# A change to a kernel

A Trainium2 kernel in raw Bass. Each change is traced through the code before it is run; then its result is given, and at the end why.

## The inputs

From the reference program:

~~~python
D_MODEL = 1024
BATCH = 1
SEQ = 512
DEPTH = 1
ATTN_HEADS = 8
ATTN_HEAD_DIM = 64
ATTN_WIDTH = ATTN_HEADS * ATTN_HEAD_DIM
IDX_HEADS = 8
IDX_DIM = 64
TOPK_MAX = 256
Q_BLOCK = 128
REL_BUCKETS = 32
REL_MAX_DISTANCE = 128
RWKV_HEADS = 8
RWKV_HEAD_DIM = 64
RWKV_WIDTH = RWKV_HEADS * RWKV_HEAD_DIM
DECAY_LORA = 64
AAA_LORA = 64
GATE_LORA = 160
FFN_HIDDEN = ((8 * D_MODEL + 3 * 256 - 1) // (3 * 256)) * 256
RMS_EPS = 1e-6
GN_EPS = 64e-5
ATTN_SPLITS = (ATTN_WIDTH, ATTN_WIDTH, ATTN_WIDTH, IDX_HEADS * IDX_DIM, IDX_DIM, IDX_HEADS)
RWKV_SPLITS = (RWKV_WIDTH, RWKV_WIDTH, RWKV_WIDTH, DECAY_LORA, AAA_LORA, GATE_LORA)
ATTN_IN = sum(ATTN_SPLITS)
RWKV_IN = sum(RWKV_SPLITS)
GATE_IN = 2 * D_MODEL
IN_WIDTH = ATTN_IN + RWKV_IN + GATE_IN
_first_inputs = first_inputs
_narrow_inputs = first_inputs
CHUNK = 64
D_RNN = 1280
RNN_HEADS = 20
RNN_HEAD_DIM = D_RNN // RNN_HEADS
CONV_WIDTH = 4
LRU_C = 8.0
D_SGU = 1024
SGU_GROUPS = 8
SGU_BLOCK = 128
N_BRANCH = 2
def setup_inputs(seed=0):
    out = dict(first_inputs(seed))
    for name, value in second_inputs(seed + 1).items():
        if name != "x":
            out[name + "_2"] = value
    for name, value in third_inputs(seed + 2).items():
        if name != "x":
            out[name + "_3"] = value
    return out
def setup_inputs(seed=0):
    import zlib
    import numpy as np
    out = dict(_drawn_inputs(seed))
    spreads = {}
    factors = {'norm_mix_g_2': 2.677,
     'lru_lambda_2': 82.104,
     'a_log_3': 2.977,
     'g_norm_mlp_3': 2.869,
     'conv_w_2': 26.448,
     'conv_b_2': 55.36,
     'lru_w_a_2': 29.344,
     'lru_b_a_2': 64.0,
     'lru_w_x_2': 25.672,
     'lru_b_x_2': 64.0,
     'w_branch_a_2': 8.0}
    for name, (base, spread) in spreads.items():
        noise = np.random.default_rng([zlib.crc32(name.encode()), seed]).standard_normal(out[name].shape)
        drawn = base * np.exp(spread * noise) if base else spread * noise
        out[name] = __import__('jax').numpy.asarray(drawn.astype(out[name].dtype))
    for name, factor in factors.items():
        out[name] = (out[name] * factor).astype(out[name].dtype)
    return out
~~~

## The kernel

This version passes the check below. Parts that the changes do not touch are left out, as marked.

~~~python
from contextlib import ExitStack
import numpy as np
import concourse.bass as bass
from concourse import mybir
F32 = mybir.dt.float32
F32R = mybir.dt.float32r
ALU = mybir.AluOpType
ACT = mybir.ActivationFunctionType
P = 128
T = 512
NT = T // P
D = 1024
DC = D // P
HD = 64
# ... lines 15 to 92 left out
    def up(self, sem):
        self.made[sem.name] = self.made.get(sem.name, 0) + 1
        return 1
    def own(self, sem):
        return self.made[sem.name]
    def next(self, sem, k=1):
        self.seen[sem.name] = self.seen.get(sem.name, 0) + k
        return self.seen[sem.name]
def program(nc, a, out):
    ctx = ExitStack()
    with ctx:
# ... lines 104 to 118 left out
        work = ctx.enter_context(nc.sbuf_tensor("work", [P, NW * T], F32))
        work_r = [nc.alloc_sbuf_tensor_at(f"work_r{g}", [P, min(GROUP, NW - g * GROUP) * T], F32R,
                                          offset=work_at + g * GROUP * T * 4) for g in range(-(-NW // GROUP))]
        bank = [ctx.enter_context(nc.psum_tensor(f"bank{i}", [P, T], F32)) for i in range(8)]
        sems = {}
        def S(name):
            if name not in sems:
                sems[name] = ctx.enter_context(nc.semaphore(name))
            return sems[name]
        psum_for = {"act": S("psum_for_act"), "dve": S("psum_for_dve"),
                    "act_beside": S("beside_for_act"), "dve_beside": S("beside_for_dve")}
        evac_by = {"act": S("evac_by_act"), "dve": S("evac_by_dve"),
                   "act_beside": S("beside_by_act"), "dve_beside": S("beside_by_dve")}
        landed = [S(f"slab_landed_{i}") for i in range(RING)]
        def W(i, n=1):
            if i >= NW:
                g, k = divmod(i - NW, DC)
                return (x_raw if g else xh_plain)[:, k:k + n, :].rearrange("p c t -> p (c t)")
            return work[:, i * T:(i + n) * T]
# ... lines 138 to 150 left out
        def V(name, i=0):
            at = VEC[name][0] + i
            return vec[:, at:at + 1]
# ... lines 154 to 161 left out
        pair = C("pair")
# ... lines 163 to 194 left out
        HIGH_2 = list(range(29, 29 + RC + 8))
# ... lines 196 to 205 left out
        entries = {
            "in_a": (32, "mix1", list(range(40, 48)), list(range(48, 56)), (56, 57, 58)),
            "up1_0": (0, "ffn1", list(range(32, 40)), [50, 51, 52, 53, 54, 55, 60, 61], (48, 49, 58)),
            "in_b": (0, "mix2", list(range(24, 32)), list(range(32, 40)), (40, 41, 42)),
            "up2_0": (0, "ffn2", list(range(37, 45)), [24, 25, 26, 27, 28, 45, 46, 47], (48, 49, 58)),
            "in_m": (0, None, list(range(40, 48)), list(range(48, 56)), (56, 57, 58)),
            "up3_0": (0, "ffn3", list(range(26, 34)), list(range(40, 48)), (48, 49, 50)),
            "end": (0, None, None, None, (48, 49, 50)),
        }
        TWICE = (59, 60, 61)
        IN_ATTENTION, IN_SEQUENCE, IN_MLSTM, IN_GLA, IN_LEVEL, IN_STATE = 4, 0, 6, 1, 0, 8
# ... lines 217 to 223 stand in the diff
        SHIFT_FROM = 16
        GLA_STEPS = [(h, half) for h in range(4) for half in (256, 128, 64, 32, 16, 8, 4, 2, 1, 0)]
        WEIGHTS = (32, 45)
        ROW, ROW_WORK = 58, 59
        VALUES = (60, 61, 16, 17)
        handed_at = {}
# ... lines 230 to 234 left out
        def _(pe):
            n = Count()
            handed = {"act": 0, "dve": 0, "act_beside": 0, "dve_beside": 0}
# ... lines 238 to 240 left out
            def hand(b, who):
                handed[who] += 1
                last[b] = (evac_by[who], handed[who])
                return 1
            def mark(stage):
                handed_at[stage] = dict(handed)
# ... lines 247 to 253 left out
            def dense(stage, n_slabs, kc, moving, whos, ready):
                handed_at[stage] = dict(handed)
# ... lines 256 to 259 left out
                def some(i, count, first):
                    for j in range(count):
# ... lines 262 to 266 left out
                        else:
                            pe.wait_ge(evac_by[who_of[j]], hand0[who_of[j]] + rank[j] + 1 +
# ... lines 269 to 286 left out
                for g in range(n_slabs):
                    w = who_of[g % RING]
                    handed[w] += 1
                    last[g % RING] = (evac_by[w], handed[w])
# ... lines 291 to 312 left out
            def merge(name, nb, high, low, n_tiles):
                layout = merge_slabs[name]
                mark(name)
# ... lines 316 to 360 left out
            def sum_tiles(tiles, b, who, lhsT, ready=None):
                if last[b]:
                    pe.wait_ge(*last[b])
                for k, t in enumerate(tiles):
                    if ready is not None:
                        pe.wait_ge(ready, n.next(ready))
                    ins = pe.matmul(bank[b][:, :], lhsT, t, start=(k == 0), stop=(k == len(tiles) - 1))
                ins.then_inc(psum_for[who], hand(b, who))
                return last[b]
# ... lines 370 to 516 left out
            steps = [(i, h) for i in range(NT) for h in range(8)]
            def logits(g):
                i, h = steps[g]
# ... lines 520 to 525 left out
            for p in range(A_ALONE, 32):
                if p == 31:
                    mark("attention")
# ... lines 529 to 532 left out
                if p in A_SUMS:
                    c = 2 * A_SUMS.index(p)
                    for e in range(2):
                        sum_tiles([W(48 + c + e)], 4 + e, "act", pair, S("qk_square"))
                if p in A_FLIPS:
                    if p == A_FLIPS[0]:
                        pe.wait_ge(S("table_back"), n.next(S("table_back"), 16))
                    c = 2 * A_FLIPS.index(p)
                    flips((c, c + 1))
                    if p == A_FLIPS[-1]:
                        mark("flipped")
                if p in A_VALUES:
                    if p == A_VALUES[0]:
                        pe.wait_ge(S("qk_normed"), n.next(S("qk_normed"), 8))
                    for e in range(2):
                        t = 2 * A_VALUES.index(p) + e
                        turn([(W(8 + c)[:, t * P:(t + 1) * P], c * P) for c in range(4)], 4 + e, "act")
                if p in A_SCORES:
                    if p == A_SCORES[0]:
                        pe.wait_ge(*last[A_TILES.index(31) % RING])
                        turn([(W(31)[:, t * P:(t + 1) * P], t * P) for t in range(NT)], 4, "dve")
                    g = 2 * A_SCORES.index(p)
                    for e in range(2):
                        index_score(1 + (g + e) // 8, (g + e) % 8)
            def turn_probs(g):
                i, h = steps[g]
                pe.wait_ge(S("probs_ready"), n.next(S("probs_ready")))
                turned[g] = turn([(W(57 + g % 2)[:, s * P:(s + 1) * P], s * P) for s in range(i + 1)], 6, "act")
            def values(g):
                i, h = steps[g]
                r = slice(HD * (h % 2), HD * (h % 2) + HD)
                pe.wait_ge(*turned[g])
                if last[7]:
                    pe.wait_ge(*last[7])
                for s in range(i + 1):
# ... lines 568 to 605 stand in the diff
            pe.wait_ge(S("operands_ready_2"), n.next(S("operands_ready_2")))
            ar = W(0, 8).rearrange("p (c n s t) -> p c n s t", c=4, n=NT, s=2)
            half = [slice(0, HD), slice(HD, P)]
            pairs = [(c, par) for c in range(4) for par in range(2)]
            cols = lambda c, par: slice((2 * c + par) * HD, (2 * c + par + 1) * HD)
            turned_at, inverse_at = {}, {}
            def masked_products(ch, heads):
# ... lines 613 to 621 left out
                if 7 in heads:
                    mark(f"products{ch}")
            def turn_operands(ch):
                cs = slice(ch * P, (ch + 1) * P)
                turned_at[ch] = [turn([(W(src + c)[:, cs], c * P) for c in range(4)], b, "act_beside")
# ... lines 627 to 645 left out
            def inverse_times(ch):
# ... lines 647 to 655 left out
                ins.then_inc(psum_for["act_beside"], hand(2, "act_beside"))
            def outputs(ch):
# ... lines 658 to 665 left out
                for c, par in pairs:
                    ins = pe.matmul(at(c, par), W(30)[:, cols(c, par)],
                                    W(PRODUCTS[ch % 2] + 2 * c + par)[:, 3 * P:4 * P], start=False, stop=(c == 3))
                    if c == 3:
                        ins.then_inc(psum_for["act_beside"], hand(par, "act_beside"))
# ... lines 671 to 698 left out
            mark("groupnorm")
            for c in range(4):
                if last[4 + c % 2]:
                    pe.wait_ge(*last[4 + c % 2])
                pe.matmul(bank[4 + c % 2][:, :], pair, W(58 + c), start=True, stop=True)\
                    .then_inc(psum_for["dve"], hand(4 + c % 2, "dve"))
            for c in range(4):
                sum_tiles([W(40 + c)], 6 + c % 2, "act", pair, S("y_square"))
# ... lines 707 to 734 left out
            pe.wait_ge(evac_by["act"], handed["act"])
# ... lines 736 to 1007 left out
        def _(act):
# ... lines 1009 to 1012 left out
            def high_part(s, i=0):
                slot = s % RING
                act.wait_ge(landed[slot], i * 16 + 16 * (s // RING + 1))
                act.copy(slab_high[:, slot, :], slab[:, slot, :]).then_inc(S("slab_high"), 1)
# ... lines 1017 to 1038 left out
            def send_gate():
# ... lines 1040 to 1046 left out
                act.copy(staging[:, s, :], bank[t % 4][:, :]).then_inc(S("gate_out"), 1)
# ... lines 1048 to 1059 left out
            def copy_tiles(stage, total, dst, fn=None):
                base = tiles(stage)
                def evacuate(i, b):
                    act.wait_ge(psum_for["act"], i * RING + (base + b + 1))
                    if fn is None:
                        act.copy(dyn(dst, i * RING + b), bank[b][:, :]).then_inc(evac, 1)
# ... lines 1066 to 1075 left out
            def x_tile(stage, c, sem, value):
# ... lines 1077 to 1088 left out
                if high:
                    act.wait_ge(S("raw_gained"), n.next(S("raw_gained")))
                    act.copy(WR(high[c]), W(low[c])).then_inc(S("raw_high"), n.up(S("raw_high")))
# ... lines 1092 to 1098 left out
            def norm(stage):
# ... lines 1100 to 1118 left out
                if entries[stage][2]:
                    for c in range(DC):
                        act.wait_ge(S("xn_raw"), n.next(S("xn_raw")))
                        act.copy(xh[:, c, :], x_raw[:, c, :]).then_inc(S("xn_high"), n.up(S("xn_high")))
                        if c in (3, 7):
                            high_next()
            def relu_up(stage, k):
                if stage in entries:
                    for t in range(RING):
                        act.wait_ge(evac_by["dve"], handed_at[f"{stage}_entry"]["dve"] + t + 1)
# ... lines 1129 to 1141 left out
            def silu_up(stage, k):
                if stage in entries:
                    for q in range(2):
                        act.wait_ge(evac_by["dve"], handed_at[f"{stage}_entry"]["dve"] + 2 * q + 1)
# ... lines 1146 to 1177 left out
            eps[1e-6], eps[64e-6], eps[64e-5], eps["one"], eps["kk"] = SM(300), SM(301), SM(302), SM(303), SM(304)
            def x_high(c):
                _, _, high, low, _ = entries["in_a"]
                act.wait_ge(S("raw_gained"), n.next(S("raw_gained")))
                act.copy(WR(high[c]), W(low[c])).then_inc(S("raw_high"), n.up(S("raw_high")))
# ... lines 1183 to 1202 left out
            act.wait_ge(evac_by["dve"], handed_at["in_a_entry"]["dve"] + RING)
            def bias_table():
                for o, b, w in ((W(57), 6, T), (W(58), 7, P)):
                    act.wait_ge(psum_for["act"], n.next(psum_for["act"]))
                    act.copy(o[0:8, 0:w], bank[b][0:8, 0:w]).then_inc(evac, n.up(evac))
# ... lines 1208 to 1216 left out
            for p in range(A_ALONE, 32):
                high_next()
                act.wait_ge(psum_for["act"], n.next(psum_for["act"]))
                act.copy(W(A_TILES[p]), bank[p % RING][:, :]).then_inc(evac, n.up(evac))
# ... lines 1221 to 1229 left out
                if p in A_SUMS:
                    c = 2 * A_SUMS.index(p)
                    for e in range(2):
                        bias, scale = (eps[6.4e-05], 1.0) if c < 4 else (eps[1e-06], 1.0 / HD)
                        act.wait_ge(psum_for["act"], n.next(psum_for["act"]))
                        act.activation(W(48 + c + e), bank[4 + e][:, :], ACT.Ln, bias=bias, scale=scale)\
# ... lines 1236 to 1241 left out
                if p in A_FLIPS:
                    for e in range(2):
                        act.wait_ge(psum_for["act"], n.next(psum_for["act"]))
                        act.copy(W(40 + 2 * A_FLIPS.index(p) + e), bank[6 + e][:, :]).then_inc(evac, n.up(evac))
                if p in A_VALUES:
                    if p == A_VALUES[0]:
                        act.wait_ge(S("qk_normed"), n.next(S("qk_normed"), 8))
                    for e in range(2):
                        act.wait_ge(psum_for["act"], n.next(psum_for["act"]))
                        act.copy(W(48 + 2 * A_VALUES.index(p) + e), bank[4 + e][:, :]).then_inc(evac, n.up(evac))
                if p in A_SCORES:
                    for e in range(2):
                        index_relu(2 * A_SCORES.index(p) + e)
            steps = [(i, h) for i in range(NT) for h in range(8)]
            act.wait_ge(S("relu_used"), n.next(S("relu_used"), 2))
            def exps(g):
                i, h = steps[g]
                b = g % 2
                act.wait_ge(S("logits_ready"), n.next(S("logits_ready")))
                act.activation(W(57 + b)[:, 0:(i + 1) * P], W(57 + b)[:, 0:(i + 1) * P], ACT.Exp, bias=SM(200 + b),
# ... lines 1262 to 1264 left out
            def turned(g):
                i, h = steps[g]
                act.wait_ge(psum_for["act"], n.next(psum_for["act"]))
                act.copy(W(59 + g % 2)[:, 0:(i + 1) * P], bank[6][:, 0:(i + 1) * P]).then_inc(evac, n.up(evac))
                act.wait_ge(evac, n.own(evac))
            def valued(g):
                i, h = steps[g]
                r = slice(HD * (h % 2), HD * (h % 2) + HD)
                act.wait_ge(psum_for["act"], n.next(psum_for["act"]))
                act.copy(W(32 + h // 2)[r, i * P:(i + 1) * P], bank[7][r, 0:P]).then_inc(evac, n.up(evac))
            def key_squares():
                for c in range(4):
# ... lines 1277 to 1317 stand in the diff
                act.activation(SM(4 * c, 4), w3(44 + c)[:, :, 63], ACT.Exp, scale=-EXPM05).then_inc(chain, n.up(chain))
                act.wait_ge(chain, n.own(chain))
                act.activation(W(40 + c), W(40 + c), ACT.Exp, scale=-EXPM05)\
                    .then_inc(S("decays_ready"), n.up(S("decays_ready")))
                act.activation(W(44 + c), W(48 + c), ACT.Exp, scale=-EXPM05)\
                    .then_inc(S("decays_ready"), n.up(S("decays_ready")))
                act.wait_ge(S("decays_ready"), n.own(S("decays_ready")))
# ... lines 1325 to 1330 stand in the diff
                    act.copy(o[0:HD], at[0:HD, :, 0:HD]).then_inc(S("blocks_packed"), n.up(S("blocks_packed")))
                    act.copy(o[HD:P], at[HD:P, :, HD:P]).then_inc(S("blocks_packed"), n.up(S("blocks_packed")))
            two = lambda hf: slice(hf * 256, (hf + 1) * 256)
            def start_copies(x, first):
                for hf in range(2):
                    act.wait_ge(psum_for["act"], n.next(psum_for["act"]))
                    act.copy(W(x)[:, two(hf)], bank[first + hf][:, 0:256]).then_inc(evac, n.up(evac))
            def level_copies(lv, tt):
                r = slice(HD if lv == 6 else 0, P)
                for hf in range(2):
                    act.wait_ge(psum_for["act"], n.next(psum_for["act"]))
                    act.copy(W(tt)[r, two(hf)], bank[4 + hf][r, 0:256]).then_inc(evac, n.up(evac))
            def whole_copies(xT, whole):
                for r in (slice(0, HD), slice(HD, P)):
# ... lines 1345 to 1351 stand in the diff
                pack_blocks([W3(PRODUCTS[ch % 2], 8)[:, :, 0:P]], PACKED[ch % 2], 8)
                start_copies(LEVEL_X[ch % 2], 6)
            def inverse_times():
                act.wait_ge(for_beside, n.next(for_beside))
                act.mul(W(56), bank[2][:, :], -1.0).then_inc(by_beside, n.up(by_beside))
            def outputs(ch):
                for par in range(2):
                    r = slice(HD * par, HD * par + HD)
                    act.wait_ge(for_beside, n.next(for_beside))
                    act.copy(yv[r, :, ch * P:(ch + 1) * P], bank[par][r, :].rearrange("p (c t) -> p c t", c=4))\
                        .then_inc(by_beside, n.up(by_beside))
            def branch_highs(tiles_, high, low):
                for c in tiles_:
                    act.copy(WR(high[c]), W(low + c)).then_inc(S("branch_high"), n.up(S("branch_high")))
# ... lines 1366 to 1372 left out
            for ch in range(NT):
# ... lines 1374 to 1383 left out
                for dst, b in ((28, 0), (29, 1), (30, 2)):
                    act.wait_ge(for_beside, n.next(for_beside))
                    act.copy(W(dst), bank[b][:, :]).then_inc(by_beside, n.up(by_beside))
# ... lines 1387 to 1391 left out
            act.wait_ge(by_beside, n.own(by_beside))
            gates_back(1, 8, a["x"])
            for c in range(4):
                act.wait_ge(evac_by["dve"], handed_at["groupnorm"]["dve"] + c + 1)
                act.activation(W(40 + c), W(58 + c), ACT.Square).then_inc(S("y_square"), n.up(S("y_square")))
            for c in range(4):
                act.wait_ge(psum_for["act"], n.next(psum_for["act"]))
                act.activation(W(44 + c), bank[6 + c % 2][:, :], ACT.Ln, bias=eps[0.00064], scale=1.0 / HD)\
# ... lines 1400 to 1404 left out
            def merge(name, block_no, sg, high, low, n_branch, x_from, merged):
# ... lines 1406 to 1410 left out
                elif block_no == 2:
# ... lines 1412 to 1416 left out
                for j in range(DC):
# ... lines 1418 to 1420 left out
                    if j + 1 < DC:
                        if j:
                            act.wait_ge(evac_by["dve"], handed_at[name]["dve"] + nb * j)
# ... lines 1424 to 1426 left out
                    act.activation(W(sg + nb * (j % 2), nb), W(sg + nb * (j % 2), nb), ACT.Sigmoid)\
                        .then_inc(S("sigmoids_ready"), n.up(S("sigmoids_ready")))
                    if j:
                        act.wait_ge(S("merged_ready"), n.next(S("merged_ready")))
                        act.copy(xh[:, j - 1, :], W(merged + j - 1))\
                            .then_inc(S("merged_high"), n.up(S("merged_high")))
                act.wait_ge(S("merged_ready"), n.next(S("merged_ready")))
                act.copy(xh[:, DC - 1, :], W(merged + DC - 1))\
# ... lines 1435 to 1437 left out
            for q in range(2):
                act.wait_ge(evac_by["dve"], handed_at["in_b_entry"]["dve"] + 2 * q + 2)
# ... lines 1440 to 1455 left out
            for c in range(RC):
                act.wait_ge(psum_for["act"], n.next(psum_for["act"]))
                act.activation(W(31 + c), bank[4][:, :], ACT.Sigmoid, bias=V("ba", c)).then_inc(evac, n.up(evac))
                act.wait_ge(psum_for["act"], n.next(psum_for["act"]))
                act.activation(W(c), bank[5][:, :], ACT.Sigmoid, bias=V("bx", c)).then_inc(evac, n.up(evac))
            act.wait_ge(evac, n.own(evac))
            act.wait_ge(S("softplus_ready"), n.next(S("softplus_ready")))
            for c in range(RC):
                act.activation(W(41 + c), W(31 + c), ACT.Tanh, scale=SM(20 + c)).then_inc(chain, n.up(chain))
# ... lines 1465 to 1496 left out
            act.activation(W(45), bank[5][:, :], ACT.Ln, bias=eps[1e-06], scale=1.0 / D).then_inc(evac, n.up(evac))
# ... lines 1498 to 1501 left out
            for t in range(NT):
                for hf in range(2):
                    act.wait_ge(psum_for["act"], n.next(psum_for["act"]))
                    act.copy(W(37 + 2 * t + hf), bank[6 + hf][:, :]).then_inc(evac, n.up(evac))
# ... lines 1506 to 1517 left out
            for t in range(18 - RING):
# ... lines 1519 to 1522 left out
                act.copy(W(12 + t if t < 6 else t - 6), bank[t % RING][:, :]).then_inc(evac, 1)
# ... lines 1524 to 1526 left out
            act.wait_ge(evac_by["dve"], handed_at["in_m_entry"]["dve"] + RING)
            act.activation(W(18)[0:4, :], W(16)[0:4, :], ACT.Identity, bias=V("bi")[0:4]).then_inc(chain, n.up(chain))
            act.activation(W(19)[0:4, :], W(17)[0:4, :], ACT.Identity, bias=V("bf")[0:4]).then_inc(chain, n.up(chain))
# ... lines 1530 to 1537 left out
            for c in range(4):
                act.activation(W(12 + c), W(12 + c), ACT.Sigmoid).then_inc(chain, n.up(chain))
            act.wait_ge(psum_for["act"], n.next(psum_for["act"]))
            act.copy(SM(100, 16), bank[4][:, 0:16]).then_inc(evac, n.up(evac))
            act.wait_ge(evac, n.own(evac))
            for t in range(NT):
                act.wait_ge(psum_for["act"], n.next(psum_for["act"]))
                act.copy(W(25 + t), bank[4 + t % 2][:, :]).then_inc(evac, n.up(evac))
# ... lines 1546 to 1556 left out
            def floor_copy(h):
                act.wait_ge(psum_for["act"], n.next(psum_for["act"]))
                act.copy(W(FLOOR[h % 2]), bank[6][:, :]).then_inc(evac, n.up(evac))
                act.wait_ge(evac, n.own(evac))
            def rates():
                act.activation(W(17)[32:36, :], W(17)[32:36, :], ACT.Sigmoid)\
                    .then_inc(S("beta_ready"), n.up(S("beta_ready")))
                act.wait_ge(S("beta_ready"), n.own(S("beta_ready")))
            def decays():
# ... lines 1566 to 1572 left out
                act.activation(SM(60)[32:36], V("alog")[32:36], ACT.Exp).then_inc(chain, n.up(chain))
# ... lines 1574 to 1612 left out
            act.activation(W(18, 4), W(18, 4), ACT.Ln, bias=eps["one"]).then_inc(S("lf_parts"), n.up(S("lf_parts")))
# ... lines 1614 to 1616 left out
            for t in range(NT):
                act.wait_ge(psum_for["act"], n.next(psum_for["act"]))
                act.copy(W(22 + t), bank[6 + t % 2][:, :]).then_inc(evac, n.up(evac))
# ... lines 1620 to 1625 left out
            def head_square(h):
                act.wait_ge(psum_for["act"], n.next(psum_for["act"]))
                act.copy(W(37 + h), bank[7][:, :]).then_inc(evac, n.up(evac))
# ... lines 1629 to 1650 left out
            act.activation(W(37, 4), W(37, 4), ACT.Ln, bias=eps[1e-06], scale=1.0 / P).then_inc(chain, n.up(chain))
# ... lines 1652 to 1663 left out
            for c in range(8):
                act.wait_ge(psum_for["act"], n.next(psum_for["act"]))
                act.activation(W(c), bank[4 + c % 2][:, :], ACT.Ln, bias=eps[1e-06]).then_inc(evac, n.up(evac))
# ... lines 1667 to 1670 left out
            for t in range(16 - FIRST_D):
# ... lines 1672 to 1674 left out
                act.copy(W(FIRST_D + t), bank[t % RING][:, :]).then_inc(evac, 1)
# ... lines 1676 to 1687 left out
            for t in range(NT):
                act.wait_ge(psum_for["act"], n.next(psum_for["act"]))
                act.copy(W(VALUES[t]), bank[4 + t % 2][:, :]).then_inc(evac, n.up(evac))
            early[1] = (32 + EARLY_M + EARLY_L) * DC + sum(IN_GDN)
            send_gates(0, early[1] // DC)
            for t in range(NT):
                act.wait_ge(psum_for["act"], n.next(psum_for["act"]))
                act.copy(W(18 + t), bank[4 + t % 2][:, :]).then_inc(evac, n.up(evac))
# ... lines 1696 to 1707 left out
            for ch in range(NT):
                act.wait_ge(psum_for["act"], n.next(psum_for["act"]))
                act.copy(W(40), bank[5][:, :]).then_inc(evac, n.up(evac))
# ... lines 1711 to 1731 left out
        def _(dve):
# ... lines 1733 to 1832 left out
            def split_hidden(p, h0, i, per, b, first=0):
# ... lines 1834 to 1838 left out
                dve.tensor_tensor(low, raw, plain(high), ALU.subtract).then_inc(S("hidden_split"), 1)
# ... lines 1840 to 1858 left out
            def squared_up(stage, p, k):
# ... lines 1860 to 1864 left out
                a0, h0 = handed_at[stage]["act"], hidden[0]
                low = W3(hidden_at(p)[1], 8)
                s0 = n.made.get(S("hidden_square").name, 0)
                with dve.Fori(0, k // RING) as i:
                    for b in range(RING):
                        dve.wait_ge(evac_by["act"], i * RING + (a0 + b + 1))
# ... lines 1871 to 1876 left out
            def gated_up(stage, p, k):
# ... lines 1878 to 1882 left out
                a0, h0, base = handed_at[stage]["act"], hidden[0], handed_at[stage]["dve"]
                low = W3(hidden_at(p)[1], 8)
                with dve.Fori(0, k // 2) as i:
                    for q in range(2):
                        dve.wait_ge(evac_by["act"], i * 2 + (a0 + q + 1))
# ... lines 1888 to 1906 left out
            def merge(name, nb, sg, out_at, tmp):
# ... lines 1908 to 1912 left out
                for j in range(DC):
                    dve.wait_ge(S("sigmoids_ready"), n.next(S("sigmoids_ready")))
                    for g in range(nb):
                        first = name == "w_merge1"
                        dve.wait_ge(psum_for["dve"], base + (MERGE_1.index((j, g)) if first else nb * j + g) + 1)
# ... lines 1918 to 1961 left out
            for p in range(DC // 2):
# ... lines 1963 to 1967 left out
                for c in (2 * p, 2 * p + 1):
                    dve.wait_ge(S("raw_high"), n.next(S("raw_high")))
                    dve.tensor_tensor(WR(low[c]), W(low[c]), plain(WR(high[c])), ALU.subtract)\
# ... lines 1971 to 1978 left out
            for c in range(8):
                dve.wait_ge(S("qk_rstd"), n.next(S("qk_rstd")))
                dve.scalar_tensor_tensor(W(c), W(c), V("qg" if c < 4 else "kg"), W(48 + c), ALU.mult, ALU.mult)\
# ... lines 1982 to 1988 left out
            def add_score(i, h):
                w = (i + 1) * P
                sc = work[:, mask_at[i]:mask_at[i] + w]
                dve.wait_ge(evac_by["act"], scored[8 * (i - 1) + h])
# ... lines 1993 to 2022 left out
            steps = [(i, h) for i in range(NT) for h in range(8)]
            def add_max(g):
                i, h = steps[g]
# ... lines 2026 to 2035 left out
            def scale_probs(g):
                i, h = steps[g]
# ... lines 2038 to 2044 left out
            for g in range(len(steps)):
                if g + 1 < len(steps):
                    add_max(g + 1)
                scale_probs(g)
                if picked[NT - 1] < PICKS:
                    top_k(NT - 1, 1)
                k = g - SHIFT_FROM
                if 0 <= k < len(shift_tiles):
                    t = shift_tiles[k]
# ... lines 2054 to 2075 stand in the diff
                    .then_inc(chain, n.up(chain))
                dve.wait_ge(chain, n.own(chain))
                dve.tensor_tensor(W(20 + c), W(20 + c), W(57 + c % 2), ALU.mult).then_inc(chain, n.up(chain))
                dve.tensor_tensor(W(52 + c), W(KEYS + c), W(52 + c), ALU.mult).then_inc(chain, n.up(chain))
# ... lines 2080 to 2091 stand in the diff
            ar = W(0, 8).rearrange("p (c n s t) -> p c n s t", c=4, n=NT, s=2)
            for c in range(4):
                dve.wait_ge(S("decays_ready"), n.next(S("decays_ready"), 3))
                dve.tensor_tensor(ar[:, c, :, 0, :], w3(KEYS + c), w3(40 + c), ALU.mult).then_inc(chain, n.up(chain))
                dve.tensor_tensor(ar[:, c, :, 1, :], w3(16 + c), w3(44 + c), ALU.mult).then_inc(chain, n.up(chain))
            dve.tensor_tensor(SM(20, 12).rearrange("p (c n) -> p c n", c=4), c4(44)[:, :, 0:3, 127], SM(0,
# ... lines 2098 to 2107 left out
            two = lambda name: C(name, 0, 2 * P).unsqueeze(1).broadcast_to([P, 2, 2 * P])
            s3 = W(31)[:, 0:4 * HD].rearrange("p (c v) -> p c v", c=4)
            eight = lambda i: W(i, 2).rearrange("p (h t) -> p h t", h=8)
            for_beside, by_beside = psum_for["dve_beside"], evac_by["dve_beside"]
            def masked_products(ch, heads):
                for h in heads:
                    dve.wait_ge(for_beside, n.next(for_beside))
                    dve.tensor_tensor(W(PRODUCTS[ch % 2] + h).rearrange("p (a b) -> p a b", a=2), bank[h % 4][:,
                        :].rearrange("p (a b) -> p a b", a=2), two("strict"), ALU.mult)\
                        .then_inc(by_beside, n.up(by_beside))
            def start_chunk(ch):
                dve.wait_ge(by_beside, n.own(by_beside))
                inverse_start([W3(PRODUCTS[ch % 2], 8)[:, :, 0:P]], LEVEL_X[ch % 2] + 1, 8)
            def right_side():
                r4 = W(57).rearrange("p (c s v) -> p c s v", c=4, s=2)
                for par in range(2):
                    dve.wait_ge(for_beside, n.next(for_beside))
                    dve.tensor_copy(r4[:, :, par, :], bank[par][:, 0:4 * HD].rearrange("p (c v) -> p c v", c=4))\
                        .then_inc(by_beside, n.up(by_beside))
            def state(ch):
                dve.wait_ge(for_beside, n.next(for_beside))
                u3 = bank[3][:, 0:4 * HD].rearrange("p (c v) -> p c v", c=4)
                gg = SM(20, 12).rearrange("p (c n) -> p c n", c=4)[:, :, ch:ch + 1].broadcast_to([P, 4, HD])
                if ch == 0:
                    dve.tensor_copy(s3, u3).then_inc(by_beside, n.up(by_beside))
                else:
                    dve.tensor_tensor(s3, s3, u3, ALU.add).then_inc(by_beside, n.up(by_beside))
                dve.wait_ge(by_beside, n.own(by_beside))
# ... lines 2136 to 2161 left out
            for c in range(4):
                dve.wait_ge(S("y_rstd"), n.next(S("y_rstd")))
                dve.scalar_tensor_tensor(W(58 + c), W(58 + c), V("lnw", c), W(44 + c), ALU.mult, ALU.mult)\
                    .then_inc(chain, n.up(chain))
                dve.wait_ge(chain, n.own(chain))
                dve.scalar_tensor_tensor(W(58 + c), W(58 + c), V("lnb", c), W(16 + c), ALU.add, ALU.add)\
# ... lines 2168 to 2183 left out
            for c in range(RC):
# ... lines 2185 to 2188 left out
                dve.tensor_scalar(W(21 + c), xr[:, c, 0:T], V("convw", c), V("convb", c), ALU.mult, ALU.add)\
                    .then_inc(chain, n.up(chain))
                dve.wait_ge(chain, n.own(chain))
                for k in range(1, 4):
                    sig = S("conv_done") if (c, k) == (RC - 1, 3) else chain
                    dve.scalar_tensor_tensor(W(21 + c), xr[:, c, k:k + T], V("convw", k * RC + c), W(21 + c),
# ... lines 2195 to 2229 left out
            for c in range(RC):
                dve.wait_ge(evac_by["act"], handed_at["lru"]["act"] + 2 * c + 2)
# ... lines 2232 to 2254 left out
            for c in range(8):
# ... lines 2256 to 2259 left out
                dve.tensor_scalar(W(29 + c), W(29 + c), V("lnb2", c), None, ALU.add).then_inc(sig, n.up(sig))
# ... lines 2261 to 2297 left out
            dve.wait_ge(evac_by["act"], handed_at["c_turned"]["act"])
# ... lines 2299 to 2323 left out
            for h in range(4):
# ... lines 2325 to 2329 left out
                dve.wait_ge(evac_by["act"], handed_at[f"floor{h}"]["act"] + 1)
# ... lines 2331 to 2385 left out
            def collect(i):
                h, half = GLA_STEPS[i]
                w0, b = WEIGHTS[h % 2], 4 + i % 2
# ... lines 2389 to 2423 left out
            for c in range(12):
                dve.wait_ge(evac_by["act"], handed_at["in_d"]["act"] + c + 1)
                dve.tensor_scalar(W(18 + c), W(c), V("conv3", 36 + c), None, ALU.mult).then_inc(chain, n.up(chain))
# ... lines 2427 to 2502 left out
            for ch in range(NT):
                if ch:
                    dve.wait_ge(psum_for["dve"], n.next(psum_for["dve"]))
                    dve.tensor_tensor(W(39), W(VALUES[ch]), bank[4][:, :], ALU.subtract).then_inc(evac, n.up(evac))
# ... lines 2507 to 2536 left out
        def _(pool):
# ... lines 2538 to 2592 left out
            pool.wait_ge(evac_by["act"], handed_at["flipped"]["act"])
            steps = [(i, h) for i in range(NT) for h in range(8)]
            def biases(g):
# ... lines 2596 to 2601 left out
                if g >= 2:
                    pool.wait_ge(evac_by["dve"], handed_at["attention"]["dve"] + g - 1)
# ... lines 2604 to 2607 left out
            pool.wait_ge(evac_by["act"], handed_at["attention"]["act"])
            for i, name, rows in zip(LOW_RANK, ("w2a2", "g2a", "g2b"), (P, P, 32)):
                pool.dma_start(W(i)[0:rows, :], a[name]).then_inc(S("lora_loads"), 16)
            for g in range(len(steps)):
# ... lines 2612 to 2614 left out
                if 0 <= k < len(shift_tiles):
                    if k >= 2:
                        pool.wait_ge(S("shift_done"), n.next(S("shift_done")))
# ... lines 2618 to 2691 left out
def arrays_of(i):
# ... lines 2693 to 2754 left out
    W_ = 512
    m0, l0 = 0, 4 * W_ + 8
    d0 = l0 + 4 * W_ + 16
    g0 = d0 + 4 * W_ + 8
# ... lines 2759 to 2790 left out
~~~

## The check

Each version is built for the chip and then run in the instruction-level simulator with its race detector on. The run must end, and the outputs must be finite and agree with the reference within bounds. A version can fail by a data race, a semaphore race, a deadlock, NaN or inf, wrong values, a read of memory that it has not written, or a refusal by the build. The simulator fills memory that was never written with NaN and refuses most reads of bytes that still belong to an earlier tile.

## Change 1, to the kernel above

~~~diff
--- before.py
+++ after.py
@@ -217,7 +217,9 @@
         AFTER_ATTENTION = 16
         KEYS, SQUARES, RK, LOW_RANK = 8, 4, 0, (12, 13, 14)
         IN_SGU, UV_AHEAD = 3, 2
-        shift_tiles = list(range(16, 30)) + [31]
+        shift_tiles = [28] + list(range(20, 24)) + list(range(16, 20)) + list(range(24, 28)) + [29, 31]
+        KEYS_FROM, HIDDEN_AT, RATES_AT = 21, 20, (30, 31)
+        RATE_BANKS, KEY_BANKS = (0, 4, 0, 4), (6, 7, 2, 3)
         A_TILES = list(range(16)) + [30, 31] + list(range(16, 30))
         A_ALONE, A_SUMS, A_FLIPS, A_VALUES, A_SCORES = 8, range(9, 13), range(13, 17), (15, 16), range(18, 30)
         PICKS, PICKS_ALONE = TOPK // 8, 4
@@ -568,38 +570,40 @@
                     ins = pe.matmul(bank[7][r, 0:P], W(48 + s)[:, h * HD:(h + 1) * HD],
                                     W(59 + g % 2)[:, s * P:(s + 1) * P], start=(s == 0), stop=(s == i))
                 ins.then_inc(psum_for["act"], hand(7, "act"))
+            def rates(c):
+                s = slice(c * P, (c + 1) * P)
+                for e in range(2):
+                    b, r = RATE_BANKS[c] + e, slice(e * HD, (e + 1) * HD)
+                    if last[b]:
+                        pe.wait_ge(*last[b])
+                    pe.matmul(bank[b][:, :], W(LOW_RANK[0])[r, s], W(28)[r, :], start=True, stop=True)\
+                        .then_inc(psum_for["act_beside"], hand(b, "act_beside"))
             for g in range(len(steps) + 1):
                 if g + 1 < len(steps):
                     logits(g + 1)
                 if g < len(steps):
                     early_gates(IN_ATTENTION)
+                    if g in RATES_AT:
+                        if g == RATES_AT[0]:
+                            pe.wait_ge(S("lora_ready"), n.next(S("lora_ready")))
+                            pe.wait_ge(S("lora_loads"), n.next(S("lora_loads"), 48))
+                        rates(RATES_AT.index(g))
                     turn_probs(g)
                 if g >= 1:
                     values(g - 1)
-            mark("rwkv")
-            def low_rank(c):
-                s = slice(c * P, (c + 1) * P)
-                wa, g0, g1 = (W(i) for i in LOW_RANK)
-                if last[4]:
-                    pe.wait_ge(*last[4])
-                pe.matmul(bank[4][:, :], wa[0:HD, s], W(28)[0:HD, :], start=True, stop=True)\
-                    .then_inc(psum_for["act"], hand(4, "act"))
-                if last[5]:
-                    pe.wait_ge(*last[5])
-                pe.matmul(bank[5][:, :], wa[HD:P, s], W(28)[HD:P, :], start=True, stop=True)\
-                    .then_inc(psum_for["act"], hand(5, "act"))
-                if last[6]:
-                    pe.wait_ge(*last[6])
-                pe.matmul(bank[6][:, :], g0[:, s], W(29), start=True, stop=False)
-                pe.matmul(bank[6][:, :], g1[0:32, s], W(31)[0:32, :], start=False, stop=True)\
-                    .then_inc(psum_for["act"], hand(6, "act"))
             mark("key_sums")
             for c in range(4):
-                sum_tiles([W(SQUARES + c)], 4 + c, "dve", pair, S("kk_square"))
-            pe.wait_ge(S("lora_ready"), n.next(S("lora_ready"), 3))
-            pe.wait_ge(S("lora_loads"), n.next(S("lora_loads"), 48))
+                sum_tiles([W(SQUARES + c)], KEY_BANKS[c], "dve", pair, S("kk_square"))
+            for c in (2, 3):
+                rates(c)
+            pe.wait_ge(S("lora_ready"), n.next(S("lora_ready"), 2))
             for c in range(4):
-                low_rank(c)
+                s = slice(c * P, (c + 1) * P)
+                if last[c]:
+                    pe.wait_ge(*last[c])
+                pe.matmul(bank[c][:, :], W(LOW_RANK[1])[:, s], W(29), start=True, stop=False)
+                pe.matmul(bank[c][:, :], W(LOW_RANK[2])[0:32, s], W(31)[0:32, :], start=False, stop=True)\
+                    .then_inc(psum_for["act"], hand(c, "act"))
             for c in range(4):
                 sum_tiles([W(RK + c)], 4 + c, "dve", pair, S("rk_ready"))
             pe.wait_ge(S("operands_ready"), n.next(S("operands_ready")))
@@ -1277,41 +1281,43 @@
                     act.wait_ge(S("kk_raw"), n.next(S("kk_raw")))
                     act.activation(W(SQUARES + c), W(KEYS + c), ACT.Square)\
                         .then_inc(S("kk_square"), n.up(S("kk_square")))
-            def hidden_layers():
-                act.wait_ge(S("shift_done"), n.next(S("shift_done"), 15))
-                act.activation(W(28)[0:HD, :], W(28)[0:HD, :], ACT.Tanh).then_inc(S("lora_ready"), n.up(S("lora_ready")))
-                act.activation(W(29), W(29), ACT.Sigmoid).then_inc(S("lora_ready"), n.up(S("lora_ready")))
-                act.activation(W(31)[0:32, :], W(31)[0:32, :], ACT.Sigmoid)\
-                    .then_inc(S("lora_ready"), n.up(S("lora_ready")))
+            for_beside, by_beside = psum_for["act_beside"], evac_by["act_beside"]
+            def rates(c):
+                for e, o, bias in ((0, 40, "w0"), (1, 52, "a0")):
+                    act.wait_ge(for_beside, n.next(for_beside))
+                    act.activation(W(o + c), bank[RATE_BANKS[c] + e][:, :], ACT.Sigmoid, bias=V(bias, c))\
+                        .then_inc(by_beside, n.up(by_beside))
             for g in range(len(steps) + 2):
                 if g < len(steps):
                     exps(g)
-                elif g == len(steps):
-                    key_squares()
+                if g == HIDDEN_AT:
+                    act.wait_ge(S("shift_done"), n.next(S("shift_done")))
+                    act.activation(W(28)[0:HD, :], W(28)[0:HD, :], ACT.Tanh)\
+                        .then_inc(S("lora_ready"), n.up(S("lora_ready")))
+                if g == len(steps):
+                    rates(0)
                 if 1 <= g <= len(steps):
                     turned(g - 1)
+                if g == len(steps):
+                    key_squares()
                 if g >= 2:
                     valued(g - 2)
                 if g == len(steps):
-                    hidden_layers()
+                    rates(1)
                 send_gates(IN_ATTENTION if g < len(steps) else 0)
             send_gates(0, AFTER_ATTENTION)
-            def low_rank(c):
-                act.wait_ge(psum_for["act"], n.next(psum_for["act"]))
-                act.activation(W(40 + c), bank[4][:, :], ACT.Sigmoid, bias=V("w0", c)).then_inc(evac, n.up(evac))
-                act.wait_ge(psum_for["act"], n.next(psum_for["act"]))
-                act.activation(W(52 + c), bank[5][:, :], ACT.Sigmoid, bias=V("a0", c)).then_inc(evac, n.up(evac))
-                act.wait_ge(psum_for["act"], n.next(psum_for["act"]))
-                act.copy(W(36 + c), bank[6][:, :]).then_inc(evac, n.up(evac))
+            for c in (2, 3):
+                rates(c)
+            act.wait_ge(S("shift_done"), n.next(S("shift_done"), 14))
+            act.activation(W(29), W(29), ACT.Sigmoid).then_inc(S("lora_ready"), n.up(S("lora_ready")))
+            act.activation(W(31)[0:32, :], W(31)[0:32, :], ACT.Sigmoid).then_inc(S("lora_ready"), n.up(S("lora_ready")))
             for c in range(4):
                 act.wait_ge(evac_by["dve"], handed_at["key_sums"]["dve"] + c + 1)
                 act.activation(W(SQUARES + c), W(SQUARES + c), ACT.Ln).then_inc(chain, n.up(chain))
-                act.wait_ge(chain, n.own(chain))
+            act.wait_ge(chain, n.own(chain))
             for c in range(4):
                 act.activation(W(SQUARES + c), W(SQUARES + c), ACT.Exp, bias=eps["kk"], scale=-0.5)\
                     .then_inc(S("kk_rstd"), n.up(S("kk_rstd")))
-            for c in range(4):
-                low_rank(c)
             w3 = lambda i: W(i).rearrange("p (n t) -> p n t", n=NT)
             for c in range(4):
                 act.wait_ge(S("decay_sums"), n.next(S("decay_sums")))
@@ -1325,6 +1331,9 @@
                 act.activation(W(48 + c), W(48 + c), ACT.Exp, scale=EXPM05)\
                     .then_inc(S("decays_ready"), n.up(S("decays_ready")))
             act.wait_ge(S("decays_ready"), n.own(S("decays_ready")))
+            for c in range(4):
+                act.wait_ge(psum_for["act"], n.next(psum_for["act"]))
+                act.copy(W(36 + c), bank[c][:, :]).then_inc(evac, n.up(evac))
             def pack_blocks(sources, packed, heads):
                 for k, at in enumerate(sources):
                     o = W(packed).rearrange("p (h t) -> p h t", t=HD)[:, k * heads:(k + 1) * heads, :]
@@ -1345,7 +1354,6 @@
                     act.copy(whole[r, :, r], W(xT).rearrange("p (h t) -> p h t", t=HD)[r])\
                         .then_inc(S("inverse_whole"), n.up(S("inverse_whole")))
             eight = lambda i: W(i, 2).rearrange("p (h t) -> p h t", h=8)
-            for_beside, by_beside = psum_for["act_beside"], evac_by["act_beside"]
             yv = W(58, 4).rearrange("p (c t) -> p c t", c=4)
             def start_chunk(ch):
                 act.wait_ge(evac_by["dve_beside"], handed_at[f"products{ch}"]["dve_beside"])
@@ -2054,22 +2062,40 @@
                     dve.wait_ge(S("shift_diff"), n.next(S("shift_diff")))
                     dve.scalar_tensor_tensor(W(t), W(38 + k % 2), V("mu", t - 16), W(t), ALU.mult, ALU.add)\
                         .then_inc(S("shift_done"), n.up(S("shift_done")))
-            for c in range(4):
-                dve.tensor_scalar(W(KEYS + c), W(20 + c), V("kk", c), None, ALU.mult)\
-                    .then_inc(S("kk_raw"), n.up(S("kk_raw")))
+                c = g - KEYS_FROM
+                if 0 <= c < 4:
+                    dve.wait_ge(S("shift_done"), shift_tiles.index(20 + c) + 1)
+                    dve.tensor_scalar(W(KEYS + c), W(20 + c), V("kk", c), None, ALU.mult)\
+                        .then_inc(S("kk_raw"), n.up(S("kk_raw")))
             dve.tensor_scalar(SM(40, 4), vec[:, VEC["ka"][0]:VEC["ka"][0] + 4], -1.0, 1.0, ALU.mult, ALU.add)\
                 .then_inc(chain, n.up(chain))
             dve.wait_ge(chain, n.own(chain))
-            for c in range(4):
-                dve.wait_ge(psum_for["dve"], n.next(psum_for["dve"]))
-                dve.tensor_scalar(W(SQUARES + c), bank[4 + c][:, :], 1e-24, 2.0 ** 30, ALU.max, ALU.mult)\
-                    .then_inc(evac, n.up(evac))
-            for c in range(4):
-                dve.wait_ge(evac_by["act"], handed_at["rwkv"]["act"] + 3 * c + 2)
+            w3 = lambda i: W(i).rearrange("p (n t) -> p n t", n=NT)
+            def decay_scan(c):
+                dve.wait_ge(evac_by["act_beside"], 2 * c + 1)
                 for t in range(NT):
                     cs = slice(t * P, (t + 1) * P)
                     dve.tensor_tensor_scan(W(44 + c)[:, cs], ones, W(40 + c)[:, cs], 0.0, ALU.mult, ALU.add)\
                         .then_inc(chain, n.up(chain))
+            def decay_sums(c):
+                dve.wait_ge(chain, n.own(chain))
+                dve.tensor_tensor(w3(48 + c), w3(44 + c), w3(44 + c)[:, :, 63:64].broadcast_to([P, NT, P]), ALU.subtract)\
+                    .then_inc(chain, n.up(chain))
+                dve.wait_ge(chain, n.own(chain))
+                dve.tensor_tensor(W(40 + c), W(48 + c), W(40 + c), ALU.subtract)\
+                    .then_inc(S("decay_sums"), n.up(S("decay_sums")))
+            for c in range(2):
+                decay_scan(c)
+            for c in range(4):
+                dve.wait_ge(psum_for["dve"], n.next(psum_for["dve"]))
+                dve.tensor_scalar(W(SQUARES + c), bank[KEY_BANKS[c]][:, :], 1e-24, 2.0 ** 30, ALU.max, ALU.mult)\
+                    .then_inc(evac, n.up(evac))
+            for c in range(4):
+                if c >= 2:
+                    decay_scan(c)
+                decay_sums(c)
+            for c in range(4):
+                dve.wait_ge(evac_by["act_beside"], 2 * c + 2)
                 dve.wait_ge(S("kk_rstd"), n.next(S("kk_rstd")))
                 dve.tensor_tensor(W(KEYS + c), W(KEYS + c), W(SQUARES + c), ALU.mult).then_inc(chain, n.up(chain))
                 dve.tensor_scalar(W(57 + c % 2), W(52 + c), V("ka", c), SM(40 + c), ALU.mult, ALU.add)\
@@ -2080,12 +2106,6 @@
                 dve.wait_ge(chain, n.own(chain))
                 dve.scalar_tensor_tensor(W(RK + c), W(16 + c), V("rk", c), W(20 + c), ALU.mult, ALU.mult)\
                     .then_inc(S("rk_ready"), n.up(S("rk_ready")))
-                w3 = lambda i: W(i).rearrange("p (n t) -> p n t", n=NT)
-                dve.tensor_tensor(w3(48 + c), w3(44 + c), w3(44 + c)[:, :, 63:64].broadcast_to([P, NT, P]), ALU.subtract)\
-                    .then_inc(chain, n.up(chain))
-                dve.wait_ge(chain, n.own(chain))
-                dve.tensor_tensor(W(40 + c), W(48 + c), W(40 + c), ALU.subtract)\
-                    .then_inc(S("decay_sums"), n.up(S("decay_sums")))
             c4 = lambda i: W(i, 4).rearrange("p (c n t) -> p c n t", c=4, n=NT)
             dve.wait_ge(S("rk_ready"), n.own(S("rk_ready")))
             dve.wait_ge(psum_for["dve"], n.next(psum_for["dve"], 4))
~~~

### Trace

**Step 1. The diff in order.**
- Constants: `shift_tiles` becomes [28, 20..23, 16..19, 24..27, 29, 31], still 15 entries. New are `KEYS_FROM`=21, `HIDDEN_AT`=20, `RATES_AT`=(30, 31), `RATE_BANKS` and `KEY_BANKS`.
- PE: `rates(c)` writes two banks for `act_beside`. c=0 and 1 go inside the attention loop. `mark("rwkv")` and `low_rank` go. Key sums use banks 6, 7, 2, 3. Rates 2 and 3 follow, then the gate products in banks 0..3 for `act`.
- ACT: `rates(c)` writes W(40+c) and W(52+c). Tanh moves to g=20. The sigmoids of W(29) and W(31) come after the loop. One chain wait follows four Ln. The W(36+c) copies come after the decays.
- ACT: `for_beside` and `by_beside` are defined earlier.
- DVE: keys W(8+c) are made at g=21..24. `decay_scan` writes W(44+c), `decay_sums` writes W(48+c) and W(40+c), and key sums are read from `KEY_BANKS`. The old decay subtraction block goes.

**Step 2. Shift order and W(28).** Tile 28 is k=0 at DVE g=16 and raises `shift_done` to 1. The gain index is `t - 16`, so it follows the tile. ACT at g=20 waits for 1, applies tanh to W(28)[0:64] and raises `lora_ready` to 1. PE at g=30 waits for `lora_ready` 1 and `lora_loads` 48 before reading W(28) and W(12). The untouched half W(28)[64:128] is also final at `shift_done` 1, and ACT's wait carries that to PE. ACT later waits for 1+14=15, and PE for 1+2=3. ACT raises `lora_ready` three times in all, so the counts meet.

**Step 3. Can the tanh wait close a circle?** DVE g=16 needs exps(16) from ACT, which precedes ACT g=20. The pool's diffs wait only on `shift_done` from k=2. The pool loads wait on `handed_at["attention"]["act"]`, which is before the loop. No circle.

**Step 4. Keys at g=21..24.** For c=0, `shift_tiles.index(20)+1` is 2, raised at g=17; for c=3 it is 5, raised at g=20. DVE waits on its own completions, so W(20+c) is final. The write goes to W(8..11), earlier than before. Printed readers of W(8..11) are the `A_VALUES` turns at p=15 and 16, which fill W(48..51); those finish before logits begin to be consumed. Could `mask_at` put score rows in W(8..11)? Its definition is left out, so this stays a residual risk. ACT takes `kk_raw` four times at g=32, matching four increments.

**Step 5. Banks of rates(0) at PE g=30.** Banks 0 and 1 are gate banks, since `send_gate` uses `bank[t % 4]`. Would a gate tile need bank 0 before ACT reaches g=32? `early_gates(4)` adds four steps a turn, and `early[1] // DC` shows eight steps to a tile. So 32 turns give 128 steps, 16 tiles, agreeing with `AFTER_ATTENTION = 16`. Tile 12 (bank 0) ends at g=25, tile 13 (bank 1) at g=27, tile 14 at g=29, tile 15 (bank 3) spans g=30 and 31. Thus PE at g=31 does not wait on `act_beside` for bank 0. The body of `early_gates` is left out, but this arithmetic fits. Tile 15's open group is alone in bank 3, so no `first_mm` clears its bits.

**Step 6. Banks of rates(1) at g=31.** Banks 4 and 5 wait for `last[4]` and `last[5]`. If those are logits 30 and 31, DVE consumes logits 31 at its g=30. That add does not depend on PE g=31. The two matmuls of a pair use different row groups but different banks, so the row-tile collision in the Trainium skill's PSUM page is avoided.

**Step 7. ACT order at the end of the loop.** At g=32 it runs rates(0), turned(31), key_squares, valued(30), rates(1). PE issued rates(0) at g=30 and rates(1) before turn_probs(31). values(31) waits for turned(31) and valued(30), both given without needing values(31). At g=33 ACT does valued(31). PE's key sums wait for `last[6]` (turned 31), `last[7]` (valued 31), and gate tiles 14 and 15, the latter served by `send_gates(0, AFTER_ATTENTION)` at the latest, before ACT's rates(2). PE then gives rates(2) and rates(3). This closes by running on both sides.

**Step 8. ACT's writes into attention tiles.** W(40), W(41), W(52), W(53) are written at g=32. W(40..47) hold the flipped table used for biases. exps(31) waited on `logits_ready` for 31, after the bias of 31 was consumed. W(52) and W(53), if masks lie there, are also past their last add. W(28) stays intact through rates(3).

**Step 9. `act_beside` values.** ACT raises 1,2 for c=0, 3,4 for c=1, up to 7,8. DVE waits 2c+1 for W(40+c) and 2c+2 for W(52+c): 1 and 2, then 7 and 8 at c=3. No earlier printed use of `act_beside` shifts the base. Every increment of it is by ACT in its order.

**Step 10. DVE's writes.** decay_scan(0) and (1) write W(44), W(45), whose bias use ended before add_max(31) on DVE. decay_sums(0) writes W(48), read as values by PE values(31). Before it DVE waits for four `psum_for["dve"]` increments by key sums, issued after values(31); the TensorE page says matmuls complete in program order. Also the bank 7 key sum waited for valued(31). Ordered. `decay_sums` waits `n.own(chain)` before reading the scan, then again before W(40+c).

**Step 11. The key norm.** ACT waits key_sums base + c+1, which DVE raises after scans 0 and 1, needing only `act_beside` 1 and 3. Four Ln, one chain wait, four Exp: each W(4+c) is complete. `kk_rstd` is raised before ACT waits `decay_sums`; DVE gives all `decay_sums` before waiting `kk_rstd`, needing at most `act_beside` 7. No circle. Squares W(4+c) overwrite attention keys at g=32, after logits 31 as before.

**Step 12. Gate products.** PE waits `last[0]`, `last[1]` from rates(2) and `last[2]`, `last[3]` from DVE, then `start` and `stop` in one bank. Four `act` increments meet ACT's four waits. ACT writes W(36..39) after `shift_done` 15, so W(38) and W(39) are free of diffs. The rk sums in banks 4 and 5 wait for rates(3), and 6 and 7 for DVE. ACT's late copies delay masked products only through `last`; the opening of that function is left out. The copies need nothing from them.

**Step 13. Removed waits.** `handed_at["rwkv"]` had its printed reader removed; left-out pool lines cannot be checked. The old c-by-c wait is replaced by 2c+2. The later reader of W(36+c) is left out, but `y_rstd` comes from ACT far later.

**Step 14. Weighing.** No fault is found in printed lines. The riskiest new access is the early write of W(8..11) at g=21, resting on the place of `mask_at`; next is DVE's W(48) write, closed by `dve.wait_ge(psum_for["dve"], n.next(psum_for["dve"]))`. The forecast is a pass, with a race as the main alternative.

Verdict before the run: it passes the check (chance of passing: 77 in 100).

### Result

The version passed the check.

## Why change 1 passed

A near version failed with a data race:

~~~text
RaceCondition: Single-core race (core 0)
WRITE(work) without proper synchronization with prior op READ(work) which is PE instruction #1404, but this WRITE is only synchronized with PE instructions through #1385.
Prior Instruction I-1797 :  PE Matmult wait:S[evac_by_act]>=136 out=[dt.float32@bank7_set:[[512, 64], [1, 128]]] in=[dt.float32@work_set+30208:[[31744, 128], [1, 128]], dt.float32@work_set+24960:[[31744, 128], [1, 64]]] start_tensor_calc=True stop_tensor_calc=False tile_size=(128, 64) tile_position=(0, 0) 
[cut]
~~~

From that version to this one:

~~~diff
--- before.py
+++ after.py
@@ -2072,5 +2072,5 @@
             dve.wait_ge(chain, n.own(chain))
             w3 = lambda i: W(i).rearrange("p (n t) -> p n t", n=NT)
-            def decay_sums(c):
+            def decay_scan(c):
                 dve.wait_ge(evac_by["act_beside"], 2 * c + 1)
                 for t in range(NT):
@@ -2078,4 +2078,5 @@
                     dve.tensor_tensor_scan(W(44 + c)[:, cs], ones, W(40 + c)[:, cs], 0.0, ALU.mult, ALU.add)\
                         .then_inc(chain, n.up(chain))
+            def decay_sums(c):
                 dve.wait_ge(chain, n.own(chain))
                 dve.tensor_tensor(w3(48 + c), w3(44 + c), w3(44 + c)[:, :, 63:64].broadcast_to([P, NT, P]), ALU.subtract)\
@@ -2085,10 +2086,12 @@
                     .then_inc(S("decay_sums"), n.up(S("decay_sums")))
             for c in range(2):
-                decay_sums(c)
+                decay_scan(c)
             for c in range(4):
                 dve.wait_ge(psum_for["dve"], n.next(psum_for["dve"]))
                 dve.tensor_scalar(W(SQUARES + c), bank[KEY_BANKS[c]][:, :], 1e-24, 2.0 ** 30, ALU.max, ALU.mult)\
                     .then_inc(evac, n.up(evac))
-            for c in range(2, 4):
+            for c in range(4):
+                if c >= 2:
+                    decay_scan(c)
                 decay_sums(c)
             for c in range(4):
~~~

The weak place is W(48), which holds attention values until `values(31)` and is then overwritten by `decay_sums(0)`.

In the near version the renamed function held both the scan and the subtraction, and `for c in range(2): decay_sums(c)` ran before the four key-sum waits. Its wait, `dve.wait_ge(evac_by["act_beside"], 2 * c + 1)`, is for 1. ACT raises that in `rates(0)` at g=32, after `valued(29)`. PE is thereby covered up to about `values(29)`, likely #1385. The message's read at work_set+24960 is W(48), columns 384 to 447 (h=6), beside W(59) at 30208, with bank7: the first matmul of `values(30)`, issued at PE g=31.

The passing version runs only `decay_scan` early, which writes W(44) and W(45). The write of W(48) follows four passes of `dve.wait_ge(psum_for["dve"], n.next(psum_for["dve"]))`. PE raises those in `sum_tiles`, issued after `values(31)`, and the TensorE page says matmuls complete in program order.

The deciding rule, that a writer must be ordered after the last reader, comes from the message; the order itself is from the code and that page. The original kernel wrote W(48) only after the key-sum waits too. The pass proves nothing about the chip.

The trace in hindsight. The forecast was right. Step 10 decided it: it names the W(48) write and closes it with the key-sum waits, exactly what the near version lacked. Step 14 ranked that place second, behind W(8..11). Recounts agree: index(23)+1 is 5, raised at g=20; `lora_ready` totals 3; `act_beside` reaches 8 with `rates(3)`; tile 12 ends at g=25. Step 4 left `mask_at` open, step 5 inferred `early_gates`, steps 6 and 8 assumed logits banks and mask places, step 10 the bias use of W(44) and W(45), step 11 the attention keys' place, step 12 the opening of `masked_products`, and step 13 left-out pool lines. The pass settles these for the simulator only.

To carry over. When work is moved ahead of a wait in raw semaphore code, list each tile it writes and check that the remaining waits cover that tile's last reader, not only the producer of the inputs.
